# A change to a kernel

A Trainium2 kernel in Tile. Each change is traced through the code before it is run; then its result is given, and at the end why.

## The inputs

From the reference program:

~~~python
D_MODEL = 1024
BATCH = 1
SEQ = 512
DEPTH = 2
DEC_BATCH = 1
DEC_SEQ = 32
PAST_LEN = 128
CHUNK = 64
N_MIXERS = 2
N_CONV = (DEPTH + 1) // 2
N_ATTN = DEPTH // 2
N_HEADS = 8
HEAD_DIM = 64
V_DIM = 2 * HEAD_DIM
D_FF = 2816
CONV_WIDTH = 31
CONV_STATE = CONV_WIDTH - 1
Q_BLOCK = 128
EPS = 1e-6
FFN_RES = 0.5
kernel_name = "streaming_conformer_diffattn_hybrid"
_first_inputs = setup_inputs
~~~

The reference program's inputs, by name, type and shape:

~~~text
x_prompt: float32 [1, 512, 1024]
x_sample: float32 [1, 32, 1024]
cache_k: float32 [1, 1, 128, 16, 64]
cache_v: float32 [1, 1, 128, 8, 128]
state_conv: float32 [1, 1, 30, 1024]
ffn1_norm: float32 [2, 1024]
ffn1_w_gate: float32 [2, 1024, 2816]
ffn1_w_up: float32 [2, 1024, 2816]
ffn1_w_down: float32 [2, 2816, 1024]
mix_norm: float32 [2, 1024]
ffn2_norm: float32 [2, 1024]
ffn2_w_gate: float32 [2, 1024, 2816]
ffn2_w_up: float32 [2, 1024, 2816]
ffn2_w_down: float32 [2, 2816, 1024]
conv_w_pw1: float32 [1, 1024, 2048]
conv_b_pw1: float32 [1, 2048]
conv_w_dw: float32 [1, 31, 1024]
conv_b_dw: float32 [1, 1024]
conv_ln_g: float32 [1, 1024]
conv_ln_b: float32 [1, 1024]
conv_w_pw2: float32 [1, 1024, 1024]
conv_b_pw2: float32 [1, 1024]
attn_w_qkv: float32 [1, 1024, 3072]
attn_lambda_q1: float32 [1, 64]
attn_lambda_k1: float32 [1, 64]
attn_lambda_q2: float32 [1, 64]
attn_lambda_k2: float32 [1, 64]
attn_subln: float32 [1, 128]
attn_w_o: float32 [1, 1024, 1024]
final_norm: float32 [1024]
~~~

## The kernel

This version passes the check below. Parts that the changes do not touch are left out, as marked.

~~~python
import math
from contextlib import ExitStack
import concourse.bass as bass
import concourse.tile as tile
from concourse import mybir
from concourse._compat import with_exitstack
from concourse.masks import make_identity
F32 = mybir.dt.float32
F32R = mybir.dt.float32r
AF = mybir.ActivationFunctionType
ALU = mybir.AluOpType
AX = mybir.AxisListType
P = 128
NPR = 512
NSM = 32
T = NPR + NSM
HT = T // 2
DM = 1024
KD = DM // P
DFF = 2816
KF = DFF // P
NH = 8
PAST = 128
CW = 31
ST = CW - 1
UE = ST + NPR + ST + NSM
# ... lines 27 to 35 stand in the diff
V_FIN = 48
V_BPW1 = 56
V_BDW = 72
V_LNG = 80
# ... lines 40 to 47 left out
SCHED = {
    0: dict(s=((4.5, 6.5, 9), (5.5, 8.5, 16), (9.5, 15.5, 19), (20, 20, 27)), vt=13.5, pv=31,
            sm=(5.5, 11.5, 9.5, 15), n=((17.5, 22, 32.5), (34, 35.5, 46.5)), f=(3, 0, 1.5), w=(3, 0, 2.5)),
    1: dict(s=((6.5, 6.5, 10.5), (7, 9.5, 12), (9.5, 13, 19.5), (17, 23, 25)), vt=11.5, pv=31,
            sm=(7, 10.5, 14, 17), n=((19, 21, 30), (31, 38, 45)), f=(0, 1.5, 1.5), w=(0.5, 1, 4)),
    2: dict(s=((7, 7.5, 10), (8, 11.5, 14), (13, 13.5, 17), (12.5, 15.5, 17.5)), vt=9.5, pv=19.5,
# ... lines 54 to 65 left out
D_T = (0, 1, 2, 3)
P_T = (4, 5, 6, 7)
# ... lines 68 to 71 left out
def trunk_kernel(ctx, tc, xT, ckT, cv, stT, stP, wtp, vec, gu0, dn0, pw1, pw2, gu1, dn1,
                 gu2, dn2, qkv, wo, gu3, dn3, yT, kT, vT, cpT, csT):
    nc = tc.nc
    const = ctx.enter_context(tc.tile_pool(name="const", bufs=1))
    xp = ctx.enter_context(tc.tile_pool(name="xp", bufs=1))
    wraw = ctx.enter_context(tc.tile_pool(name="wraw", bufs=3))
    wsp = ctx.enter_context(tc.tile_pool(name="wsp", bufs=3))
    tp = ctx.enter_context(tc.tile_pool(name="tp", bufs=2))
    dr = ctx.enter_context(tc.tile_pool(name="dr", bufs=2, space=bass.MemoryType.DRAM))
    def f32(t):
        return t.bitcast(F32)
# ... lines 83 to 86 left out
    ones_d = const.tile([P, P], F32, name="ones_d")
# ... lines 88 to 97 left out
    lexp = const.tile([P, 2], F32, name="lexp")
    ngain = const.tile([P, V_FIN], F32, name="ngain")
    x = [xp.tile([P, T], F32, name=f"x{k}") for k in range(KD)]
    def vcol(c):
# ... lines 102 to 112 stand in the diff
        c = {"ring": ring, "ap": ap, "n": n, "uses": uses}
        rings[ring].append(c)
        return c
    def whole(c):
        items.append((len(units), None, 2))
        units.append({"chunk": c, "left": 2})
        return len(units) - 1
    def pair(pieces):
        for i in range(len(pieces)):
# ... lines 122 to 194 stand in the diff
        units[u].setdefault("pos", start)
# ... lines 196 to 208 stand in the diff
            nc.gpsimd.dma_start(out=c["t"].rearrange("p (a c) -> p a c", a=2), in_=c["add"], accum_op=ALU.add)
    def used(c):
        c["uses"] -= 1
        if c["uses"] == 0:
            load(c["ring"])
    def open_unit(u):
        hi = wsp.tile([P, WMAX], F32R, tag="whi", name="whi")
        lo = wsp.tile([P, WMAX], F32R, tag="wlo", name="wlo")
        units[u]["t"] = (hi, lo)
    def w_hi():
# ... lines 219 to 237 stand in the diff
    def at_unit():
        return items[pos["item"]][0] if pos["item"] < len(items) else len(units)
    def w_ahead(i):
        w_lo()
        while at_unit() <= min(i, len(units) - 1):
            w_split()
    def w_get(look=LOOK):
        i = pos["get"]
        pos["get"] += 1
# ... lines 247 to 275 stand in the diff
        wh, wl = hi[:, a:a + P], lo[:, a:a + P]
        for s in range(2):
            nc.tensor.matmul(out=ps[:, s, :HT], lhsT=wh, rhs=xh[:, s * HT:(s + 1) * HT],
                             start=first, stop=False)
        for s in range(2):
            nc.tensor.matmul(out=ps[:, s, :HT], lhsT=wh, rhs=xl[:, s * HT:(s + 1) * HT],
                             start=False, stop=False)
        for s in range(2):
            nc.tensor.matmul(out=ps[:, s, :HT], lhsT=wl, rhs=xh[:, s * HT:(s + 1) * HT],
                             start=False, stop=last)
    def pv(ps):
        return ps[:, :, :HT]
    xh, xl = {}, {}
    nst = {}
    def norm_tile(k, gc, split=True, sq=True):
        if split:
            h = xp.tile([P, T], F32R, tag=f"xh{k}", name=f"xh{k}")
            l = xp.tile([P, T], F32R, tag=f"xl{k}", name=f"xl{k}")
            nc.scalar.activation(out=h, in_=x[k], func=AF.Copy, scale=vcol(gc + k))
            nc.vector.scalar_tensor_tensor(out=l, in0=x[k], scalar=vcol(gc + k), in1=f32(h),
                                           op0=ALU.mult, op1=ALU.subtract)
            xh[k], xl[k] = h, l
        if sq:
            norm_sq(k)
    def norm_sq(k):
        if k == 0:
            nst["acc"] = tp.tile([P, T], F32, tag="acc", name="acc", bufs=1)
            nc.scalar.activation(out=nst["acc"], in_=x[k], func=AF.Square)
        else:
            sq = tp.tile([P, T], F32, tag="sq", name="sq", bufs=1)
            nc.scalar.activation(out=sq, in_=x[k], func=AF.Square)
            nc.vector.tensor_tensor(out=nst["acc"], in0=nst["acc"], in1=sq, op=ALU.add)
    xth, xtl = {}, {}
    def quarters(k, gc):
        h = xp.tile([P, T], F32R, tag=f"xh{k}", name=f"xh{k}")
        l = xp.tile([P, T], F32R, tag=f"xl{k}", name=f"xl{k}")
        g = vcol(gc + k)
        if k >= KD // 2:
            nc.scalar.activation(out=h, in_=x[k], func=AF.Copy, scale=g)
            nc.vector.scalar_tensor_tensor(out=l, in0=x[k], scalar=g, in1=f32(h), op0=ALU.mult, op1=ALU.subtract)
        else:
            d = tp.tile([P, T], F32, tag="u", name="xd")
            nc.vector.tensor_tensor(out=d[:, :HT], in0=x[k][:, :HT], in1=x[k][:, HT:], op=ALU.subtract)
            for c, src in ((slice(0, HT), x[k][:, :HT]), (slice(HT, T), d[:, :HT])):
                nc.scalar.activation(out=h[:, c], in_=src, func=AF.Copy, scale=g)
                nc.vector.scalar_tensor_tensor(out=l[:, c], in0=src, scalar=g, in1=f32(h[:, c]),
                                               op0=ALU.mult, op1=ALU.subtract)
        xh[k], xl[k] = h, l
# ... lines 324 to 330 stand in the diff
        nc.vector.scalar_tensor_tensor(out=t[:, 0:HT], in0=x[k][:, HT:], scalar=ng, in1=b[:, HT:],
                                       op0=ALU.mult, op1=ALU.add)
        nc.vector.scalar_tensor_tensor(out=t[:, HT:2 * HT], in0=x[k][:, :HT], scalar=ng, in1=t[:, 0:HT],
                                       op0=ALU.mult, op1=ALU.subtract)
        nc.vector.scalar_tensor_tensor(out=t[:, 2 * HT:], in0=t[:, HT:2 * HT], scalar=-1.0, in1=b[:, :HT],
                                       op0=ALU.mult, op1=ALU.subtract)
        h = hp.tile([P, 3 * HT], F32R, tag=f"xth{k}", name=f"xth{k}", bufs=1)
        l = hp.tile([P, 3 * HT], F32R, tag=f"xtl{k}", name=f"xtl{k}", bufs=1)
        nc.scalar.activation(out=h, in_=t, func=AF.Copy)
        nc.vector.tensor_tensor(out=l, in0=t, in1=f32(h), op=ALU.subtract)
        xth[k], xtl[k] = h, l
    QT = T // 4
    def quarter_sum(ps, lhs, src, first=True, last=True):
        for g in range(4):
            nc.tensor.matmul(out=ps[32 * g:32 * g + 32, 0:QT], lhsT=lhs[:, 0:32], rhs=src[:, g * QT:(g + 1) * QT],
                             start=first, stop=last)
    def quarter_bcast(ps, src):
        for g in range(4):
            nc.tensor.matmul(out=ps[:, g // 2, (g % 2) * QT:(g % 2 + 1) * QT], lhsT=selq[:, g, :], rhs=src,
                             start=True, stop=True)
    def keep_warm(ps, n):
        for _ in range(n):
            nc.tensor.matmul(out=ps[:, 0, 0:P], lhsT=ones_d, rhs=ones_m, start=True, stop=True)
    def quarter_rsqrt(dst, src, table):
        nc.scalar.activation(out=dst, in_=src, func=AF.Sqrt, bias=eps_t)
        if table is not None:
            nc.scalar.preload_act_table(table)
        nc.vector.reciprocal(out=dst, in_=dst)
    def norm_a(ps, srcs, table):
        for i, src in enumerate(srcs):
            quarter_sum(ps, ones_d, src, i == 0, i == len(srcs) - 1)
        nst["r4"] = tp.tile([P, QT], F32, tag="r4", name="r4", bufs=1)
        quarter_rsqrt(nst["r4"], ps[:, 0:QT], table)
# ... lines 364 to 367 left out
    def norm_c():
        nst["r"] = tp.tile([P, T], F32, tag="r", name="r", bufs=1)
        spread(nst["r"], nst["r4"])
    def norm_b(ps):
        quarter_bcast(ps, nst["r4"])
        nst["r"] = tp.tile([P, T], F32, tag="r", name="r", bufs=1)
        nc.scalar.activation(out=halves(nst["r"]), in_=pv(ps), func=AF.Copy)
    def split(src, h, l):
        nc.scalar.activation(out=h, in_=src, func=AF.Copy)
        nc.vector.tensor_tensor(out=l, in0=src, in1=f32(h), op=ALU.subtract)
# ... lines 378 to 380 left out
    def proj(ps, w, ks=range(KD)):
        cur[0] = w
        for k in ks:
            mm3(ps, w, k, xh[k], xl[k], k == 0, k == KD - 1)
    OPERAND = {"P1": (0, 0), "P5": (0, 1), "P2": (4, 0), "P3": (4, 1), "P7": ("t", 0), "P6": ("t", 1), "P4": ("t", 2)}
    def operand(kind, k):
        base, n = OPERAND[kind]
        h, l = (xth[k], xtl[k]) if base == "t" else (xh[base + k], xl[base + k])
        return h[:, n * HT:(n + 1) * HT], l[:, n * HT:(n + 1) * HT]
    def product(out, w, off, kind, first, last, ks):
        hi, lo = w
        for i, k in enumerate(ks):
            a = off + i * P
            bh, bl = operand(kind, k)
# ... lines 395 to 532 stand in the diff
            conv_body(alloc, next_gc, cp, dp)
    def conv_body(alloc, next_gc, cp, dp):
        NO = UE - ST
        WTB = 5
# ... lines 537 to 551 left out
        def pop(n):
            for _ in range(min(n, len(taps))):
                taps.pop(0)()
        def queue_taps(j):
            e = u_t[j]
            acc = []
# ... lines 558 to 682 left out
        def sums(j, first=False, last=False):
# ... lines 684 to 695 left out
        D, PT = D_T, P_T
# ... lines 697 to 740 left out
        sums(PT[3], last=True)
# ... lines 742 to 748 left out
        pr, pn = alloc(), alloc()
        keep_warm(pn, NFILL[1])
        for dst, src, p in ((rs, rs4, pr), (nb, nb4, pn)):
# ... lines 752 to 764 left out
        base = pos["get"]
# ... lines 766 to 804 left out
    def attn(mm, at, done):
        with tc.tile_pool(name="ap", bufs=1) as ap:
            attn_body(mm, at, done, ap)
    def attn_body(mm, at, done, ap):
        sc = 0.125
        st = {}
        oh, ol = {}, {}
        ev, late = [], []
        now = [0, 0, 0]
# ... lines 814 to 835 left out
        def rnorm():
            nst["r"] = tp.tile([P, T], F32, tag="r", name="r", bufs=1)
# ... lines 838 to 859 left out
        def fin_k(h):
# ... lines 861 to 866 left out
            ks = A("ks", [P, NSM], F32, 2)
# ... lines 868 to 887 left out
        def small(tag):
            return tp.tile([P, 2], F32, tag=tag, name=tag, bufs=3)
# ... lines 890 to 924 left out
        def atr(h, i):
# ... lines 926 to 933 left out
            src = p[:, :n * P].rearrange("q (b n) -> q b n", n=P)
# ... lines 935 to 937 left out
        def pvs(h):
# ... lines 939 to 942 left out
            for kb in range(4):
                q = slice(kb * P, NPR)
                ks = slice(kb * P, (kb + 1) * P)
# ... lines 946 to 994 left out
                nc.vector.tensor_copy(out=d["of"][:, NPR:T], in_=p[:, a * NSM:(a + 1) * NSM])
        def hn_s(h):
            d = st[h]
            d["sq"] = tp.tile([P, T], F32, tag="acc", name="sqo", bufs=1)
# ... lines 999 to 1062 left out
        def step():
# ... lines 1064 to 1082 left out
        for kr in (range(NH - 2), range(NH - 2, NH - 1), range(NH - 1, NH)):
            if kr[0] == NH - 1:
                run_due(10 ** 6)
            for o in range(2):
                for k in kr:
                    while k not in oh:
                        step()
                    need(("o", k))
                    mm3(ps2[o], w2[o], k, oh[k], ol[k], k == 0, k == NH - 1)
                    step()
        for o in range(KD):
            if o < 2:
                ps = ps2[o]
            else:
                ps = mm()
                w = w_get()
                for k in range(NH):
# ... lines 1100 to 1106 stand in the diff
            if o == 0:
                nc.scalar.preload_act_table(AF.Sqrt)
                nst["acc"] = tp.tile([P, T], F32, tag="acc", name="acc", bufs=1)
                nc.scalar.activation(out=nst["acc"], in_=x[o], func=AF.Square)
            else:
                sq = tp.tile([P, T], F32, tag="sq", name="sq", bufs=1)
# ... lines 1113 to 1134 stand in the diff
                t = yp.tile([P, T], F32, name=f"y{k}")
                q = nc.sync if k % 2 else nc.scalar
                for c in (range(2) if k == 0 else (None,)):
                    if c is None:
                        nc.vector.tensor_tensor(out=halves(t), in0=pv(pb), in1=halves(x[k]), op=ALU.mult)
                        q.dma_start(out=yT[:, k, :], in_=t)
                    else:
                        cs = slice(c * HT, (c + 1) * HT)
                        nc.vector.tensor_tensor(out=t[:, cs], in0=pb[:, c, :HT], in1=x[k][:, cs], op=ALU.mult)
                        (nc.sync, nc.scalar)[c].dma_start(out=yT[:, k, cs], in_=t[:, cs])
    with tc.manual_schedule():
        nc.scalar.preload_act_table(AF.Sqrt)
        def prologue():
            gates = rings["wr"][:2]
            for c in gates:
# ... lines 1150 to 1156 stand in the diff
                    nc.sync.dma_start(out=c["t"][:, a * P:b * P], in_=c["ap"][:, a * P:b * P])
            pieces = ((0, 1), (1, 2), (2, 4), (4, 8))
            for k in range(KD):
                nc.sync.dma_start(out=x[k], in_=xT[:, k, :])
                for a, b in pieces:
                    if a == k:
                        part(a, b)
# ... lines 1164 to 1175 stand in the diff
            nc.vector.memset(one_1, 1.0)
            nc.vector.memset(eps_t, EPS)
            nc.vector.memset(ones_m, 1.0 / P)
            nc.gpsimd.memset(selq, 0.0)
# ... lines 1180 to 1184 left out
                    p0 = 64 * a + 32 * c
                    nc.vector.tensor_copy(out=sel[p0:p0 + 32, 32 * a:32 * a + 32], in_=ident[p0:p0 + 32, p0:p0 + 32])
            nc.vector.tensor_scalar(out=ngain, in0=vecs[:, :V_FIN], scalar1=-1.0, scalar2=None, op0=ALU.mult)
            for k in range(KD):
# ... lines 1189 to 1202 stand in the diff
            nc.vector.tensor_tensor(out=lprod[:, 1:2], in0=vecs[0:64, V_LAM + 2:V_LAM + 3],
                                    in1=vecs[0:64, V_LAM + 3:V_LAM + 4], op=ALU.mult)
            nc.vector.tensor_scalar(out=subc, in0=vcol(V_SUB), scalar1=1.0 - LI, scalar2=None, op0=ALU.mult)
        def psum(n, shape, pool, tag, bufs):
# ... lines 1207 to 1230 stand in the diff
    a = w.reshape(k // P, P, m // P, P).transpose(2, 1, 0, 3).reshape(m // P, P, (k // P) * P)
    return a if order is None else a[np.asarray(order)]
def kernel(**inputs):
    import numpy as np
    import concourse.bacc as bacc
    from concourse.bass_utils import run_bass_kernel_spmd
    I = {n: np.asarray(v) for n, v in inputs.items()}
    def cols(v):
# ... lines 1239 to 1246 left out
    stp = np.concatenate([np.zeros((2, DM), np.float32), I["state_conv"][0, 0]], axis=0)
    stp = stp.reshape(8, 4, KD, P).transpose(3, 2, 1, 0)
    wd = I["conv_w_dw"][0].reshape(CW, KD, 4, 32)
# ... lines 1250 to 1265 left out
    pair = [i for j in range(KD) for i in (j + KD, j)]
# ... lines 1267 to 1271 left out
    pw2 = np.concatenate([w2[:, :512].reshape(4, 2, P, 512).transpose(0, 2, 1, 3).reshape(4, P, DM),
# ... lines 1273 to 1290 left out
    aps = {n: nc.dram_tensor(n, v.shape, mybir.dt.from_np(v.dtype), kind="ExternalInput").ap() for n, v in arr.items()}
    aps.update({n: nc.dram_tensor(n, s, F32, kind="ExternalOutput").ap() for n, s in outs.items()})
# ... lines 1293 to 1303 left out
~~~

## The check

Each version is built for the chip and then run in the instruction-level simulator with its race detector on. The run must end, and the outputs must be finite and agree with the reference within bounds. A version can fail by a data race, a semaphore race, a deadlock, NaN or inf, wrong values, a read of memory that it has not written, or a refusal by the build. The simulator fills memory that was never written with NaN and refuses most reads of bytes that still belong to an earlier tile. Tile gives a tile its slot at its first write; tiles of one tag take their slots in the order in which the code first writes them, while other ready work may be reordered; a deadlock over slots is found when the kernel is built. The race detector takes semaphore waits and drains, with what follows from them, as order. Queue order serves between TensorE's matmuls and transposes, except in the row-tile case below; on another engine it does not order a compute instruction's write after an earlier compute instruction's read, whatever the distance. It also counts as data races, when nothing orders them, two engines on one PSUM bank and 32-partition quadrant, reads included; two matmuls from different row tiles of one tiling mode into one bank and quadrant; and two Pool instructions in which different Q7 cores both read or both write the same 16 partitions, the cores being counted from each operand's start partition. A wait on an engine's compute instruction covers its earlier compute instructions. Most reads of SBUF or PSUM bytes last written under another tensor's name are refused, padding included.

## Change 1, to the kernel above

~~~diff
--- before.py
+++ after.py
@@ -27,9 +27,10 @@
 EPS = 1e-6
 LI = 0.8 - 0.6 * math.exp(-0.3)
 BIG = -float(2.0 ** 100)
-FCH = (8, 7, 7)
+FCH = (4, 4, 4, 4, 3, 3)
 QC = 512
 AHEAD = 4
+DLAG = 4
 V_F1 = 0
 V_MIX = 16
 V_F2 = 32
@@ -102,11 +103,13 @@
         return vecs[:, c:c + 1]
     WMAX = 1024
     RAWB, LOOK = 3, 2
-    rings = {"wr": [], "wu": [], "ws": []}
-    nload = {"wr": 0, "wu": 0, "ws": 0}
-    last_wu = [0]
+    rings = {"wr": [], "wd": [], "ws": []}
+    nload = {"wr": 0, "wd": 0, "ws": 0}
+    DEPTH = {"wd": 5, "ws": 3}
+    limit = {"wd": 0, "ws": 0}
     units, items = [], []
     pend_w = []
+    sums = {}
     pos = {"item": 0, "get": 0}
     ffn_pool = [None]
     def chunk(ring, ap, n, uses):
@@ -122,73 +125,86 @@
             items.append((len(units), i, 1))
         units.append({"pieces": pieces, "left": len(pieces)})
         return len(units) - 1
-    def plan_ffn(g, d):
-        jobs, m0 = [], 0
-        for n in FCH:
-            end = m0 + n
-            gate, up, both, dn = {}, {}, {}, []
-            for m in range(m0, end):
-                gate[m] = chunk("wr", g[2 * m], DM, 3 if m < m0 + 2 else 4)
-                up[m] = chunk("wu", g[2 * m + 1][:, QC:], QC, 1)
-                both[m] = chunk("ws", g[2 * m + 1], DM, 3)
-                both[m]["add"] = g[2 * m:2 * m + 2, :, :QC].rearrange("a p c -> p a c")
-            for o in range(KD):
-                dn.append(chunk("wr", d[o, :, m0 * P:end * P], n * P, 1 if o > 2 else 2))
-            a, b = m0, m0 + 1
-            order = [("P1", a), ("P1", b), ("P2", a), ("P2", b), ("P5", a), ("P5", b), ("P6", a), ("P7", a), ("P6", b),
-                     ("P4", a), ("P7", b), ("P3", a), ("P1", a + 2), ("P4", b), ("P2", a + 2), ("P3", b)]
-            for m in range(a + 2, end):
+    def layer_order(f, down):
+        order, m0 = [], 0
+        for c, n in enumerate(FCH):
+            a, b, end = m0, m0 + 1, m0 + n
+            if c == 0:
+                head = ("P1", "P5", "P2") if f else ("P1", "P2", "P5")
+                seq = [(kind, i) for kind in head + ("P6", "P7", "P4") for i in (a, b)]
+                seq += [("P3", a), ("P1", a + 2), ("P3", b), ("P2", a + 2)]
+                m = a + 2
+            else:
+                seq = [("P1", a), ("P2", a)]
+                m = a
+            for m in range(m, end):
                 more = m + 1 < end
-                order += [("P6", m), ("P5", m), ("P7", m), ("P1", m + 1) if more else ("D0", 0), ("P4", m),
-                          ("P2", m + 1) if more else ("D0", 1), ("P3", m)]
-            order += [("D0", 2), ("D1", 0), ("D1", 1), ("D1", 2)]
-            for o in range(3, KD):
-                order += [("D0", o), ("D1", o)]
-            ua, ub = whole(gate[a]), whole(gate[b])
-            wait = []
-            def flush():
-                if wait:
-                    u = pair([p for p, _ in wait])
-                    for h, (_, i) in enumerate(wait):
-                        jobs[i].update(unit=u, half=h)
-                    wait.clear()
-            for kind, i in order:
-                j = {"kind": kind, "i": i, "m0": m0, "n": n, "last": end == KF, "first": m0 == 0}
-                jobs.append(j)
-                if kind in ("D0", "D1"):
-                    j["ks"] = range(4) if kind == "D0" else range(4, n)
-                else:
-                    j["ks"] = range(4)
-                if kind in ("P1", "P2") and i in (a, b):
-                    j.update(unit=ua if i == a else ub, half=int(kind == "P2"))
-                elif kind in ("D0", "D1") and i > 2:
-                    if kind == "D0":
-                        flush()
-                        u = whole(dn[i])
-                    j.update(unit=u, half=int(kind == "D1"))
-                else:
-                    h = {"P1": 0, "P2": 1, "P4": 0, "P7": 0, "P5": 1, "D0": 0, "D1": 1}.get(kind)
-                    c = {"P1": gate, "P2": gate, "P4": up, "P5": both, "P7": both}.get(kind, {}).get(i)
-                    if kind in ("D0", "D1"):
-                        c = dn[i]
-                    cols = len(j["ks"]) * P
-                    wait.append(({"chunk": c, "half": h, "cols": cols, "sum": None if c else (kind, i)}, len(jobs) - 1))
-                    if len(wait) == 2:
-                        flush()
-                j["chunks"] = (gate.get(i), both.get(i))
-            flush()
+                seq += [("P6", m), ("P5", m), ("P7", m)] + [("P1", m + 1)] * more + [("P4", m)] + \
+                    [("P2", m + 1)] * more + [("P3", m)]
+            seq = [(kind, f, i, c) for kind, i in seq]
+            if c == 0 and f:
+                order += down[:4]
+                for i, s in enumerate(seq):
+                    order.append(s)
+                    if i < 4:
+                        order.append(down[4 + i])
+            elif c == 0:
+                order += seq
+            else:
+                step, nd = (len(seq) - DLAG) / (KD if end < KF else KD - 2), 0
+                for i, s in enumerate(seq):
+                    order.append(s)
+                    while nd < (KD if end < KF else KD - 2) and i + 1 >= DLAG + step * nd:
+                        order.append(down[nd])
+                        nd += 1
+                order += down[nd:]
+            down = [("D", f, o, c) for o in range(KD)]
             m0 = end
-        return jobs
+        return order, down
+    def plan_ffns(which):
+        order, down = [], []
+        for f in range(len(which)):
+            part, down = layer_order(f, down)
+            order += part
+        order += down
+        gate, up, both, jobs = {}, {}, {}, []
+        for kind, f, i, c in order:
+            g, d = which[f]
+            m0, n = sum(FCH[:c]), FCH[c]
+            j = {"kind": kind, "f": f, "i": i, "c": c, "m0": m0, "n": n, "cols": QC, "half": 0}
+            if kind == "D":
+                j["cols"] = n * P
+                src = chunk("wd", d[i, :, m0 * P:(m0 + n) * P], n * P, 1)
+            else:
+                if kind == "P1":
+                    gate[f, i] = chunk("wr", g[2 * i], DM, 4)
+                    both[f, i] = chunk("ws", g[2 * i + 1], DM, 3)
+                    both[f, i]["add"] = g[2 * i:2 * i + 2, :, :QC].rearrange("a p c -> p a c")
+                elif kind == "P4":
+                    up[f, i] = chunk("wd", g[2 * i + 1][:, QC:], QC, 1)
+                src = {"P1": gate, "P2": gate, "P4": up, "P5": both, "P7": both}.get(kind, {}).get((f, i))
+                j["half"] = int(kind in ("P2", "P5"))
+            j["src"] = src
+            jobs.append(j)
+        first = len(units)
+        for n in range(0, len(jobs), 2):
+            two = jobs[n:n + 2]
+            for h, j in enumerate(two):
+                j.update(unit=len(units), h=h)
+            pair([{"chunk": j["src"], "half": j["half"], "cols": j["cols"],
+                   "sum": (j["kind"], j["f"], j["i"])} for j in two])
+        return {"jobs": jobs, "gate": gate, "both": both, "unit": first, "end": len(units),
+                "limit": {r: len(rings[r]) for r in limit}}
     def add_rows(ap):
         for m in range(ap.shape[0]):
             whole(chunk("wr", ap[m], ap.shape[2], 1))
-    plans = []
-    for g, d, mid in ((gu0, dn0, (pw1, pw2)), (gu1, dn1, ()), (gu2, dn2, (qkv, wo)), (gu3, dn3, ())):
-        first = len(units)
-        jobs = plan_ffn(g, d)
-        plans.append({"jobs": jobs, "unit": first, "end": len(units)})
-        for w in mid:
-            add_rows(w)
+    plans = [plan_ffns([(gu0, dn0)])]
+    for w in (pw1, pw2):
+        add_rows(w)
+    plans.append(plan_ffns([(gu1, dn1), (gu2, dn2)]))
+    for w in (qkv, wo):
+        add_rows(w)
+    plans.append(plan_ffns([(gu3, dn3)]))
     start = 0
     for n, (u, h, k) in enumerate(items):
         items[n] = (u, h, start)
@@ -196,13 +212,13 @@
         start += k
     def load(ring):
         i = nload[ring]
-        if i >= (len(rings[ring]) if ring == "wr" else last_wu[0]):
+        if i >= (len(rings[ring]) if ring == "wr" else limit[ring]):
             return
         c = rings[ring][i]
         if ring == "wr":
             c["t"] = wraw.tile([P, WMAX], F32, tag="wr", name="wr")
         else:
-            c["t"] = ffn_pool[0].tile([P, c["n"]], F32, tag=ring, name=ring, bufs=3)
+            c["t"] = ffn_pool[0].tile([P, WMAX if ring == "ws" else QC], F32, tag=ring, name=ring, bufs=DEPTH[ring])
         nload[ring] += 1
         nc.sync.dma_start(out=c["t"][:, :c["n"]], in_=c["ap"])
         if ring == "ws":
@@ -219,19 +235,27 @@
         w_lo()
         if pos["item"] >= len(items):
             return
-        u = items[pos["item"]][0]
-        c = units[u]["chunk"]
-        open_unit(u)
-        n = c["n"]
-        nc.scalar.activation(out=units[u]["t"][0][:, :n], in_=c["t"][:, :n], func=AF.Copy)
-        pend_w.append((c, units[u]["t"]))
+        u, h, _ = items[pos["item"]]
+        if not h:
+            open_unit(u)
+        if h is None:
+            c = units[u]["chunk"]
+            n = c["n"]
+            src, (hi, lo) = c["t"][:, :n], (t[:, :n] for t in units[u]["t"])
+        else:
+            p = units[u]["pieces"][h]
+            n, c = p["cols"], p["chunk"]
+            src = sums.pop(p["sum"]) if c is None else c["t"][:, p["half"] * QC:p["half"] * QC + n]
+            hi, lo = (t[:, h * QC:h * QC + n] for t in units[u]["t"])
+        nc.scalar.activation(out=hi, in_=src, func=AF.Copy)
+        pend_w.append((c, src, hi, lo))
         pos["item"] += 1
     def w_lo():
         if pend_w:
-            c, (hi, lo) = pend_w.pop()
-            n = c["n"]
-            nc.vector.tensor_tensor(out=lo[:, :n], in0=c["t"][:, :n], in1=f32(hi[:, :n]), op=ALU.subtract)
-            used(c)
+            c, src, hi, lo = pend_w.pop()
+            nc.vector.tensor_tensor(out=lo, in0=src, in1=f32(hi), op=ALU.subtract)
+            if c is not None:
+                used(c)
     def w_split():
         w_hi()
         w_lo()
@@ -247,29 +271,13 @@
         w_ahead(i + look)
         units[i]["left"] = 0
         return units[i]["t"]
-    def prep_piece(sums):
-        u, h, _ = items[pos["item"]]
-        if h is None:
-            w_split()
-            return
-        if h == 0:
-            open_unit(u)
-        p = units[u]["pieces"][h]
-        n, c = p["cols"], p["chunk"]
-        src = sums[p["sum"]] if c is None else c["t"][:, p["half"] * QC:p["half"] * QC + n]
-        hi, lo = (t[:, h * QC:h * QC + n] for t in units[u]["t"])
-        nc.scalar.activation(out=hi, in_=src, func=AF.Copy)
-        nc.vector.tensor_tensor(out=lo, in0=src, in1=f32(hi), op=ALU.subtract)
-        if c is not None:
-            used(c)
-        pos["item"] += 1
-    def prep_to(limit, sums):
+    def prep_to(at_most):
         w_lo()
         while pos["item"] < len(items):
             u, h, at = items[pos["item"]]
-            if at > limit or h in (None, 0) and u >= 3 and units[u - 3]["left"]:
+            if h is None or at > at_most or h == 0 and u >= 3 and units[u - 3]["left"]:
                 break
-            prep_piece(sums)
+            w_split()
     def mm3(ps, w, c, xh, xl, first, last):
         hi, lo = w
         a = c * P
@@ -324,7 +332,7 @@
     def quarter_sums(k, gc):
         hp = ffn_pool[0]
         k4 = k + KD // 2
-        b = hp.tile([P, T], F32, tag="xg", name="xg", bufs=1)
+        b = tp.tile([P, T], F32, tag="g", name="xg")
         nc.scalar.activation(out=b, in_=x[k4], func=AF.Copy, scale=vcol(gc + k4))
         t = hp.tile([P, 3 * HT], F32, tag="xt", name="xt", bufs=1)
         ng = ngain[:, gc + k:gc + k + 1]
@@ -395,138 +403,140 @@
             for z, (wt, b) in enumerate(((hi, bh), (hi, bl), (lo, bh))):
                 nc.tensor.matmul(out=out, lhsT=wt[:, a:a + P], rhs=b, start=first and k == 0 and z == 0,
                                  stop=last and k == 3 and z == 2, skip_group_check=True)
-    def ffns(alloc, which, prologue=None):
-        with tc.tile_pool(name="hp", bufs=1) as hp:
+    def ffns(plan, which, prologue=None):
+        with tc.tile_pool(name="hp", bufs=1) as hp, \
+             tc.tile_pool(name="pf", bufs=1, space=bass.MemoryType.PSUM) as pf:
             ffn_pool[0] = hp
-            last_wu[0] = nload["wu"] + KF * len(which)
+            limit.update(plan["limit"])
             if prologue is None:
-                for _ in range(3):
-                    load("ws")
-                    load("wu")
+                for ring, n in DEPTH.items():
+                    for _ in range(n):
+                        load(ring)
             else:
                 prologue()
-            sched, tail = {}, []
-            sums = {}
-            jobs = []
-            for p, gc, done, last in which:
-                jobs += [dict(j, gc=gc, done=done, end=last, ready=n > 0) for n, j in enumerate(p["jobs"])]
-            n0 = 0
-            for w, (p, *_) in enumerate(which):
-                one_ffn(alloc, hp, jobs[n0:n0 + len(p["jobs"])], units[p["unit"]]["pos"], sums, sched, n0,
-                        w == 0)
-                n0 += len(p["jobs"])
-                pos["get"] = p["end"]
-            for j in sorted(sched):
-                for f in sched[j]:
-                    f()
-    def one_ffn(alloc, hp, jobs, base, sums, sched, n0, entry):
-        at = {(j["kind"], j["i"]): n0 + n for n, j in enumerate(jobs) if j["kind"][0] == "P"}
-        hh, hl = {}, {}
+            ffn_body(hp, pf, plan, which)
+            pos["get"] = plan["end"]
+    def ffn_body(hp, pf, plan, which):
+        jobs = plan["jobs"]
+        base = units[plan["unit"]]["pos"]
+        at = {(j["kind"], j["f"], j["i"], j["c"]): n for n, j in enumerate(jobs)}
+        hid = {}
         st = {}
-        def task(n, f):
-            sched.setdefault(n, []).append(f)
-        def part(tag, m):
-            return hp.tile([P, HT], F32, tag=tag, name=tag, bufs=2)
-        def copy_out(tag, m):
-            t = st[tag, m] = part(tag, m)
-            nc.scalar.activation(out=t, in_=st["q", m][:, 0, :HT], func=AF.Copy)
-        def gate_a(m):
-            st["g", m] = tp.tile([P, T], F32, tag="g", name="g")
-            nc.vector.tensor_tensor(out=st["g", m][:, :HT], in0=st["y", m], in1=st.pop(("e1", m)), op=ALU.add)
-        def up_b(m):
-            st["u", m] = tp.tile([P, T], F32, tag="u", name="u")
-            nc.vector.tensor_tensor(out=st["u", m][:, HT:], in0=st["q", m][:, 1, :HT], in1=st.pop(("e3", m)), op=ALU.add)
-        def up_a(m):
-            nc.scalar.activation(out=st["u", m][:, :HT], in_=st["q", m][:, 0, :HT], func=AF.Copy)
-        def up_r(m):
-            u = st["u", m]
-            nc.vector.tensor_tensor(out=u, in0=u, in1=nst["r"], op=ALU.mult)
-        def gate_b(m):
-            g = st["g", m]
-            nc.vector.tensor_tensor(out=g[:, HT:], in0=st["q", m][:, 1, :HT], in1=st.pop(("e2", m)), op=ALU.add)
-            nc.vector.tensor_tensor(out=g, in0=g, in1=nst["r"], op=ALU.mult)
-            nc.scalar.activation(out=g, in_=g, func=AF.Silu)
-        def hidden(m, k):
-            g = st["g", m]
-            nc.vector.scalar_tensor_tensor(out=g, in0=g, scalar=-1.0, in1=st.pop(("u", m)), op0=ALU.mult, op1=ALU.mult)
-            hh[k] = hp.tile([P, T], F32R, tag=f"hh{k}", name=f"hh{k}")
-            nc.scalar.activation(out=hh[k], in_=g, func=AF.Copy)
-        def hidden_lo(m, k):
-            hl[k] = hp.tile([P, T], F32R, tag=f"hl{k}", name=f"hl{k}")
-            nc.vector.tensor_tensor(out=hl[k], in0=st.pop(("g", m)), in1=f32(hh[k]), op=ALU.subtract)
-        def sum_tile(kind, m):
-            t = sums[kind, m] = hp.tile([P, QC], F32, tag=f"s{kind}", name=f"s{kind}", bufs=2)
-            return t
-        def add(kind, m, a, b, release):
-            nc.vector.tensor_tensor(out=sum_tile(kind, m), in0=a(), in1=b(), op=ALU.add)
-            for c in release:
-                used(c)
-        for (kind, m), n in at.items():
-            if kind != "P1":
-                continue
-            j = next(x for x in jobs if x["kind"] == "P1" and x["i"] == m)
-            gate, up = j["chunks"]
-            a = {k: at[k, m] for k in ("P1", "P2", "P3", "P4", "P5", "P6", "P7")}
-            def lo(c):
-                return lambda: c["t"][:, :QC]
-            def hi(c):
-                return lambda: c["t"][:, QC:]
-            def s(kind, m=m):
-                return lambda: sums[kind, m]
-            for t, kind, x0, x1, rel in ((a["P6"] - AHEAD, "P6", hi(up), lo(gate), (up, gate)),
-                                         (a["P7"] - AHEAD + 1, "P3", s("P6"), hi(gate), (gate,))):
-                task(max(t, n0), lambda kind=kind, m=m, x0=x0, x1=x1, rel=rel: add(kind, m, x0, x1, rel))
-            k = m - j["m0"]
-            for t, fn in ((a["P1"] + 1, lambda m=m: copy_out("e1", m)), (a["P2"] + 1, lambda m=m: gate_a(m)),
-                          (a["P6"] + 1, lambda m=m: copy_out("e2", m)), (a["P7"] + 1, lambda m=m: copy_out("e3", m)),
-                          (max(a["P7"], a["P5"]) + 2, lambda m=m: up_b(m)), (a["P4"] + 1, lambda m=m: up_a(m)),
-                          (a["P4"] + 2, lambda m=m: up_r(m)), (a["P3"] + 1, lambda m=m: gate_b(m)),
-                          (a["P3"] + 2, lambda m=m, k=k: hidden(m, k)), (a["P3"] + (3 if k + 1 < j["n"] else 2), lambda m=m, k=k: hidden_lo(m, k))):
-                task(t, fn)
-        if entry:
-            for k in range(KD // 2):
-                task(n0 + k, lambda k=k: quarter_sums(k, jobs[0]["gc"]))
-        def evict(o, job):
-            ps = st.pop(("d", o))
-            if job["last"] and job["end"] is not None and o == KD - 1:
-                job["end"](o, ps)
+        sched = {}
+        def task(n, f, late=False):
+            sched.setdefault(max(n, 0), ([], []))[late].append(f)
+        def ptile(tag):
+            if tag == "y":
+                return pf.tile([P, 512], F32, tag="py", name="py", bufs=2)
+            return pf.tile([P, 2, 512], F32, tag="p" + tag, name="p" + tag, bufs=2 if tag == "q" else 1)
+        def block(f, m, c, k):
+            a = {kind: at[kind, f, m, c] for kind in ("P1", "P2", "P3", "P4", "P5", "P6", "P7")}
+            gate, both = plan["gate"][f, m], plan["both"][f, m]
+            b = {}
+            def part(n):
+                b[n] = hp.tile([P, HT], F32, tag="e", name="e", bufs=6)
+                nc.scalar.activation(out=b[n], in_=st["q", f, m][:, 0, :HT], func=AF.Copy)
+            def gate_a():
+                b["g"] = tp.tile([P, T], F32, tag="g", name="g")
+                nc.vector.tensor_tensor(out=b["g"][:, :HT], in0=st["y", f, m][:, :HT], in1=b["e1"], op=ALU.add)
+            def up_b():
+                b["u"] = tp.tile([P, T], F32, tag="u", name="u")
+                nc.vector.tensor_tensor(out=b["u"][:, HT:], in0=st["q", f, m][:, 1, :HT], in1=b["e3"], op=ALU.add)
+            def up_a():
+                nc.scalar.activation(out=b["u"][:, :HT], in_=st["q", f, m][:, 0, :HT], func=AF.Copy)
+            def up_r():
+                nc.vector.tensor_tensor(out=b["u"], in0=b["u"], in1=nst["r"], op=ALU.mult)
+            def gate_b():
+                g = b["g"]
+                nc.vector.tensor_tensor(out=g[:, HT:], in0=st["q", f, m][:, 1, :HT], in1=b["e2"], op=ALU.add)
+                nc.vector.tensor_tensor(out=g, in0=g, in1=nst["r"], op=ALU.mult)
+            def silu():
+                nc.scalar.activation(out=b["g"], in_=b["g"], func=AF.Silu)
+            def prod():
+                nc.vector.scalar_tensor_tensor(out=b["g"], in0=b["g"], scalar=-1.0, in1=b["u"],
+                                               op0=ALU.mult, op1=ALU.mult)
+            def hidden():
+                t = f"{4 * (c % 2) + k}"
+                b["h"], b["l"] = (hp.tile([P, T], F32R, tag=z + t, name=z + t) for z in ("hh", "hl"))
+                nc.scalar.activation(out=b["h"], in_=b["g"], func=AF.Copy)
+            def hidden_lo():
+                nc.vector.tensor_tensor(out=b["l"], in0=b["g"], in1=f32(b["h"]), op=ALU.subtract)
+                hid[f, m] = b["h"], b["l"]
+            def total(kind, x0, x1, c1, c0=None):
+                t = sums[kind, f, m] = hp.tile([P, QC], F32, tag="s", name="s", bufs=3)
+                nc.vector.tensor_tensor(out=t, in0=x0, in1=x1, op=ALU.add)
+                b[kind] = t
+                for x_ in (c0, c1):
+                    if x_ is not None:
+                        used(x_)
+            task(a["P6"] - AHEAD, lambda: total("P6", both["t"][:, QC:], gate["t"][:, :QC], gate, both))
+            task(a["P3"] - AHEAD - 1, lambda: total("P3", b["P6"], gate["t"][:, QC:], gate))
+            task(a["P1"] + 1, lambda: part("e1"))
+            task(max(a["P3"], a["P1"] + 1) + 1, gate_a)
+            task(a["P6"] + 1, lambda: part("e2"))
+            task(a["P7"] + 1, lambda: part("e3"))
+            task(max(a["P7"], a["P5"]) + 2, up_b)
+            task(a["P4"] + 1, up_a)
+            task(a["P4"] + 2, up_r, True)
+            task(a["P3"] + 1, gate_b)
+            for z, fn in enumerate((silu, prod, hidden, hidden_lo)):
+                task(a["P3"] + (2 + z if m < KF - 1 else 1 + z // 2), fn, True)
+        def evict(j):
+            o, (gc, done, end) = j["i"], which[j["f"]]
+            ps = st.pop(("d", j["f"], o, j["c"]))
+            last = j["c"] == len(FCH) - 1
+            if last and end is not None and o == KD - 1:
+                end(o, ps, ptile("y"))
                 return
             nc.vector.scalar_tensor_tensor(out=halves(x[o]), in0=pv(ps), scalar=0.5, in1=halves(x[o]),
                                            op0=ALU.mult, op1=ALU.add)
-            if job["last"]:
-                job["done"](o)
-        for n, job in enumerate(jobs):
-            n += n0
-            prep_now(n, n0, base, sums, sched)
-            kind, i = job["kind"], job["i"]
-            u = units[job["unit"]]
-            w, off = u["t"], job["half"] * QC
-            if n == n0 + 4:
-                norm_a(alloc()[:, 0, :], [nst["acc"]], AF.Silu)
-                norm_c()
-            if kind in ("D0", "D1"):
-                if kind == "D0":
-                    st["d", i] = alloc()
-                hi, lo = w
-                for c, k in enumerate(job["ks"]):
-                    mm3(st["d", i], (hi[:, off:], lo[:, off:]), c, hh[k], hl[k], k == 0, k == job["n"] - 1)
-                if kind == "D1":
-                    task(n + 1, lambda i=i, job=job: evict(i, job))
+            if last:
+                done(o)
+        def norm():
+            norm_a(ptile("y"), [nst["acc"]], AF.Silu)
+            norm_c()
+        for f in range(len(which)):
+            for c, n in enumerate(FCH):
+                for k in range(n):
+                    block(f, sum(FCH[:c]) + k, c, k)
+            if f:
+                task(at["D", f - 1, KD - 1, len(FCH) - 1] + 3, norm)
+        for n, j in enumerate(jobs):
+            if j["kind"] == "D":
+                task(n + 1, lambda j=j: evict(j))
+        for k in range(KD // 2):
+            task(k, lambda k=k: quarter_sums(k, which[0][0]))
+        task(4, norm)
+        for n, j in enumerate(jobs):
+            now, late = sched.pop(n, ((), ()))
+            for fn in now:
+                fn()
+            prep_to(base + n + AHEAD)
+            for fn in late:
+                fn()
+            kind, f, i = j["kind"], j["f"], j["i"]
+            u = units[j["unit"]]
+            hi, lo = u["t"]
+            off = j["h"] * QC
+            if kind == "D":
+                ps = st["d", f, i, j["c"]] = ptile("d")
+                for k in range(j["n"]):
+                    hh, hl = hid[f, j["m0"] + k]
+                    mm3(ps, (hi[:, off:], lo[:, off:]), k, hh, hl, k == 0, k == j["n"] - 1)
             else:
                 if kind == "P1":
-                    st["q", i] = alloc()
+                    st["q", f, i] = ptile("q")
+                elif kind == "P2":
+                    st["y", f, i] = ptile("y")
                 if kind == "P2":
-                    if (i - job["m0"]) % 2 == 0:
-                        st["yy"] = alloc()
-                    st["y", i] = st["yy"][:, (i - job["m0"]) % 2, :HT]
-                q = st["q", i]
-                out = {"P2": st.get(("y", i)), "P5": q[:, 1, :HT], "P3": q[:, 1, :HT]}.get(kind, q[:, 0, :HT])
-                product(out, w, off, kind, kind in ("P1", "P2", "P5"), kind in ("P4", "P2", "P3"), job["ks"])
+                    out = st["y", f, i][:, :HT]
+                else:
+                    out = st["q", f, i][:, int(kind in ("P5", "P3")), :HT]
+                product(out, u["t"], off, kind, kind in ("P1", "P2", "P5"), kind in ("P4", "P2", "P3"), range(4))
             u["left"] -= 1
-    def prep_now(n, n0, base, sums, sched):
-        for f in sched.pop(n, ()):
-            f()
-        prep_to(base + n - n0 + AHEAD, sums)
+        for n in sorted(sched):
+            for fn in sched[n][0] + sched[n][1]:
+                fn()
     def conv(alloc, next_gc):
         with tc.tile_pool(name="cp", bufs=1) as cp, \
              tc.tile_pool(name="dp", bufs=1, space=bass.MemoryType.DRAM) as dp:
@@ -1100,7 +1110,7 @@
                     mm3(ps, w, k, oh[k], ol[k], k == 0, k == NH - 1)
             nc.vector.tensor_tensor(out=halves(x[o]), in0=pv(ps), in1=halves(x[o]), op=ALU.add)
             done(o)
-    def final(al):
+    def final():
         def gain(o):
             nc.scalar.activation(out=x[o], in_=x[o], func=AF.Copy, scale=vcol(V_FIN + o))
         def done(o):
@@ -1113,22 +1123,22 @@
                 nc.scalar.activation(out=sq, in_=x[o], func=AF.Square)
                 nc.vector.tensor_tensor(out=nst["acc"], in0=nst["acc"], in1=sq, op=ALU.add)
             gain(o)
-        def last(o, ps):
-            pn = al()
-            quarter_sum(pn[:, 0, :], ones_d, nst["acc"], True, False)
+        def last(o, ps, pn):
+            quarter_sum(pn, ones_d, nst["acc"], True, False)
             sq = tp.tile([P, T], F32, tag="sq", name="sq", bufs=1)
             for c in range(2):
                 cs = slice(c * HT, (c + 1) * HT)
                 nc.vector.scalar_tensor_tensor(out=x[o][:, cs], in0=ps[:, c, :HT], scalar=0.5, in1=x[o][:, cs],
                                                op0=ALU.mult, op1=ALU.add)
                 nc.scalar.activation(out=sq[:, cs], in_=x[o][:, cs], func=AF.Square)
-            quarter_sum(pn[:, 0, :], ones_d, sq, False, True)
+            quarter_sum(pn, ones_d, sq, False, True)
             nst["r4"] = tp.tile([P, QT], F32, tag="r4", name="r4", bufs=1)
-            quarter_rsqrt(nst["r4"], pn[:, 0, 0:QT], None)
+            quarter_rsqrt(nst["r4"], pn[:, 0:QT], None)
             gain(o)
-        ffns(al, [(plans[3], V_F2 + KD, done, last)])
-        with tc.tile_pool(name="yp", bufs=1) as yp:
-            pb = al()
+        ffns(plans[2], [(V_F2 + KD, done, last)])
+        with tc.tile_pool(name="yp", bufs=1) as yp, \
+             tc.tile_pool(name="psc", bufs=1, space=bass.MemoryType.PSUM) as pp:
+            pb = pp.tile([P, 2, 512], F32, name="pb")
             keep_warm(pb, NFIN)
             quarter_bcast(pb, nst["r4"])
             for k in range(KD):
@@ -1150,7 +1160,8 @@
                 c["t"] = wraw.tile([P, WMAX], F32, tag="wr", name="wr")
             for u in range(2):
                 open_unit(u)
-            pos["item"] = nload["wr"] = 2
+            pos["item"] = 4
+            nload["wr"] = 2
             nc.sync.dma_start(out=vecs[:, :V_HEAD], in_=vec[:, :V_HEAD])
             def part(a, b):
                 for c in gates:
@@ -1164,12 +1175,13 @@
                 if k == 5:
                     load("ws")
             load("ws")
-            load("wu")
-            load("wu")
+            load("wd")
+            load("wd")
             nc.sync.dma_start(out=vecs[:, V_HEAD:], in_=vec[:, V_HEAD:])
             load("wr")
             load("ws")
-            load("wu")
+            for _ in range(3):
+                load("wd")
             make_identity(nc, ident)
             nc.vector.memset(ones_d, 1.0 / DM)
             nc.vector.memset(ones_e, 1.0 / P)
@@ -1189,14 +1201,17 @@
                 quarters(k, V_F1)
                 for a, b in pieces:
                     if a == k:
-                        c = slice(a * P, b * P)
-                        for u in range(2):
-                            nc.scalar.activation(out=units[u]["t"][0][:, c], in_=gates[u]["t"][:, c], func=AF.Copy)
-                        for u in range(2):
-                            nc.vector.tensor_tensor(out=units[u]["t"][1][:, c], in0=gates[u]["t"][:, c],
-                                                    in1=f32(units[u]["t"][0][:, c]), op=ALU.subtract)
+                        hi, lo = units[a // 4]["t"]
+                        for z in range(2):
+                            c = slice(a % 4 * P + z * QC, (a % 4 + b - a) * P + z * QC)
+                            nc.scalar.activation(out=hi[:, c], in_=gates[z]["t"][:, a * P:b * P], func=AF.Copy)
+                        for z in range(2):
+                            c = slice(a % 4 * P + z * QC, (a % 4 + b - a) * P + z * QC)
+                            nc.vector.tensor_tensor(out=lo[:, c], in0=gates[z]["t"][:, a * P:b * P],
+                                                    in1=f32(hi[:, c]), op=ALU.subtract)
                 norm_sq(k)
             for c in gates:
+                used(c)
                 used(c)
             nc.vector.tensor_tensor(out=lprod[:, 0:1], in0=vecs[0:64, V_LAM:V_LAM + 1],
                                     in1=vecs[0:64, V_LAM + 1:V_LAM + 2], op=ALU.mult)
@@ -1207,24 +1222,21 @@
             def f():
                 return pool.tile(shape, F32, tag=tag, name=tag, bufs=bufs)
             return f
+        def between(o):
+            quarters(o, V_F1 + KD)
+            norm_sq(o)
+            if o >= KD // 2:
+                quarter_sums(o - KD // 2, V_F1 + KD)
+        ffns(plans[0], [(V_F1, lambda o: norm_tile(o, V_MIX), None)], prologue)
         with tc.tile_pool(name="psa", bufs=4, space=bass.MemoryType.PSUM) as pp:
-            al = psum(4, [P, 2, 512], pp, "a", 4)
-            def between(o):
-                quarters(o, V_F1 + KD)
-                norm_sq(o)
-                if o >= KD // 2:
-                    quarter_sums(o - KD // 2, V_F1 + KD)
-            ffns(al, [(plans[0], V_F1, lambda o: norm_tile(o, V_MIX), None)], prologue)
-            conv(al, V_F2)
-            ffns(al, [(plans[1], V_F2, between, None), (plans[2], V_F1 + KD, lambda o: norm_tile(o, V_MIX + KD), None)])
+            conv(psum(4, [P, 2, 512], pp, "a", 4), V_F2)
+        ffns(plans[1], [(V_F2, between, None), (V_F1 + KD, lambda o: norm_tile(o, V_MIX + KD), None)])
         def into_ffn(o):
             quarters(o, V_F2 + KD)
             norm_sq(o)
         with tc.tile_pool(name="psb", bufs=2, space=bass.MemoryType.PSUM) as pp:
             attn(psum(2, [P, 2, 512], pp, "m", 2), psum(4, [P, 512], pp, "t", 4), into_ffn)
-        with tc.tile_pool(name="psc", bufs=4, space=bass.MemoryType.PSUM) as pp:
-            al = psum(4, [P, 2, 512], pp, "c", 4)
-            final(al)
+        final()
 def _stripes(w, order=None):
     import numpy as np
     k, m = w.shape
~~~

### Trace

1. The hunks, in diff order.
 - Constants: FCH becomes six chunks (4,4,4,4,3,3), and DLAG=4 is new.
 - Rings: "wu" becomes "wd" (5 deep, QC columns wide). `limit` and a global `sums` are new.
 - Planning: `layer_order` and `plan_ffns` replace `plan_ffn`, and two FFNs may share one job list.
 - `load`, `w_hi`, `w_lo`, `prep_to`: all items, halves included, go through one pending low part.
 - `quarter_sums`: b moves from hp tag xg to tp tag g.
 - `ffns`/`ffn_body`: new PSUM pool pf (py 2, pq 2, pd 1), tags e and s, and new task times.
 - `final`: takes pn from py, and pb from its own pool.
 - Prologue: the first gates are split into units 0 and 1 in the new layout, with two `used` calls each.
 - Top level: psa now surrounds only conv.

2. Sizes. FCH sums to 22 = KF. In hp, before: xg 2176, xt 3264, xth/xtl 26112, ws 12288, wu 6144, hh/hl 34816, parts 6528, sums 8192, which makes 99520 B. After: xt 3264, xth/xtl 26112, ws 12288, wd 10240, hh/hl 34816 (tags 0..7), e 6×1088=6528, s 6144, which makes 99392 B. No growth. PSUM pf: py 2×1 bank, pq 2×2, pd 1×2, total 8 of 8 banks. psa, psb and psc open only when pf is closed. The matmul outputs are 272 fp32 columns, inside one bank. This closes.

3. Do the planned jobs cover everything? For c=0, n=4: P1,P2,P5,P6,P7,P4 for 0 and 1, then P3(0),P1(2),P3(1),P2(2), then the loop for m=2,3. For c=5: P1,P2 of block 19, then 19,20,21, with six D jobs inside and two after. Per FFN there are 154 P and 48 D jobs, 202 in all, so every pair has two pieces. D needs at most 4·128=512 columns, the half width. Closed.

4. Do the prologue splits match the units? Items 0..3 are P1(0),P1(1),P2(0),P2(1). Unit 0 therefore holds the first halves of gates 0 and 1 and unit 1 their second halves. The code takes `units[a // 4]` and destination column `a % 4 * P + z * QC`. For (4,8): unit 1, columns 0..511 and 512..1023. `pos["item"] = 4` agrees. Each gate has 4 uses: two are taken here and two by the totals. Closed.

5. Are the sums written before they are split? For f=0, block 0: P6 is job 6 and P3 job 12. The P6 total runs at 6-4=2, and item 6 is split in `prep_to(base + 2 + 4)`, after the `now` tasks. The P3 total runs at 7 and item 12 is split at 8. The pop in `w_hi` occurs after both, while `b["P6"]` still names the tile for the second total. Ring wd is filled in job order and used in that order. Closed.

6. Across the two layers: D0..D3, P1a, D4, P1b, D5, P5a, D6, P5b, D7, P2a. P1 and P5 read xh[0..3], written by evictions at n+1, the last of them before P1a. P2 reads xh[4..7], and the eviction of D7 runs at P2a before the product. The reads are covered.

7. Tag py has two slots. Who takes them? In f=0 the head is ("P1","P2","P5"), so jobs 0,1 are P1(0),P1(1), jobs 2,3 are P2(0),P2(1), and job 4 is P5(0). `elif kind == "P2": st["y", f, i] = ptile("y")` gives y(0) at job 2 and y(1) at job 3. Both slots are then held.

8. When is y(0) released? Its only reader is `gate_a`: `in0=st["y", f, m][:, :HT]`. It is queued by `task(max(a["P3"], a["P1"] + 1) + 1, gate_a)`. With a["P3"]=12 and a["P1"]=0 that is job 13. For block 1, a["P3"]=14 gives job 15. Neither slot has had its reader issued before job 13.

9. Does anything ask for a third py before job 13? `task(4, norm)` runs `norm_a(ptile("y"), [nst["acc"]], AF.Silu)` ahead of job 4. Its first write is `quarter_sum(ps, ones_d, src, ...)` on TensorE. That write needs the slot of y(0) or y(1), and their last reads stand nine and eleven jobs later in the code.

10. Can those reads run first? The FFN code is inside `with tc.manual_schedule():`, so it is emitted in the order written. The norm matmul waits for a slot that `gate_a` on VectorE frees. VectorE meets the `reciprocal` of `quarter_rsqrt` before `gate_a`, and that reads the Sqrt result of the norm matmul's PSUM. The loop is: norm matmul → gate_a release → reciprocal ahead of it on VectorE → Sqrt → norm matmul. The Trainium skill describes the VectorE queue as strict FIFO, so gate_a cannot overtake. On TensorE the later products likewise stand behind the norm matmul. No line between jobs 3 and 4 frees a py tile; `quarter_sums` and `part("e1")` read x and pq only. This follows to a cycle.

11. Is the same met later? In the joint plan, norm for f=1 is at D7+3. P2a is D7+1 and P2b is D7+2, both before the norm, while their gate_a follow P3. The same shortage recurs. Between ordinary blocks it does not: P2(m+2) comes after P3(m)+1, so at most y(m) and y(m+1) are live.

12. Remaining places. `gate_a` is inserted before `gate_b` at the same job, so g's first half is written before it is used. Tag e keeps e1 longer: blocks 0 and 1 hold e1,e2,e3 each, six tiles for six slots, and block 2's e1 at job 14 comes after e1(0) was read at 13. While they are live, the y tiles and the norm take separate banks, so no shared bank arises from them. `last` takes its py after all the gates are done. DVE reads at most one PSUM operand in each new instruction, and the lo/hi copies are in SBUF.

13. Weighing. Values, space, unit layout and ring order close. The third py tile at job 4 is asked for on every schedule that keeps the written order, before its slots can be released. It is the first thing met, during the first FFN. The forecast is a deadlock over PSUM slots of tag py, most likely found when the kernel is built.

Verdict before the run: it deadlocks (chance of passing: 4 in 100).

### Result

The version deadlocked.

~~~text
DeadlockException: Deadlock detected!
Tile ws_388 (needed by I-389, InstDMACopy from kernel.py::223) is waiting for a slot of tag 'ws' (without tag= or offset=, a tile's tag is its name) of pool 'hp' (bufs=3); all of that tag's slots are held by ws_125, ws_130, ws_140.
Tile py_371 (needed by I-372, InstMatmult from kernel.py::353) is waiting for a slot of tag 'py' (without tag= or offset=, a tile's tag is its name) of pool 'pf' (bufs=2); all of that tag's slots are held by py_331, py_358.
If the tiles on a line above must be live at the same time, raise bufs= for their tag or give some of them another tag.
  line 1305, in kernel: with tile.TileContext(nc) as tc:
~~~

## Trying a fix

Steps 7 to 11 found it. py_331 and py_358 are the y tiles of blocks 0 and 1; py_371 is the norm's, first written by matmul I-372. ws_388 likely waits on weight splits behind the same VectorE stall. The first two blocks of each FFN need gate_a before the norm.

~~~diff
--- before.py
+++ after.py
@@ -473,5 +473,5 @@
             task(a["P3"] - AHEAD - 1, lambda: total("P3", b["P6"], gate["t"][:, QC:], gate))
             task(a["P1"] + 1, lambda: part("e1"))
-            task(max(a["P3"], a["P1"] + 1) + 1, gate_a)
+            task(max(a["P2" if c == 0 and k < 2 else "P3"], a["P1"] + 1) + 1, gate_a)
             task(a["P6"] + 1, lambda: part("e2"))
             task(a["P7"] + 1, lambda: part("e3"))
~~~

gate_a now runs at jobs 3 and 4, in job 4 queued before the norm; in the second layer at D7+2 and D7+3, again before it. The new risk is tag g, two slots: moving every block would put block 2's gate_a at 16, before hidden_lo(0) at 17. Left at 23, it fits. The xg tiles of quarter_sums are released in time. Tag e only loosens. A fault hidden behind the first remains possible. Chance of passing: 84 in 100.

The patched version passed the check.

The run confirms that queueing `gate_a` from P2 for the first two blocks removes the deadlock, and that no second fault was hidden for the check; the patched version was not run on a chip. The patch cures the fault. It gives up little of the change: both `g` slots are held from jobs 3 and 4, not 13 and 15. The same line mends the later norm. That ws_388 was a knock-on fits the pass.

## Why change 1 failed

The rule is that, when all slots of a tag are held, the last reader of the slot that the next request takes must not stand in its queue behind work that waits for that request. It rests on `with tc.manual_schedule():` and on the in-order VectorE queue, which together close the wait.

Before the change, y(0) and y(1) shared one tile, `st["yy"]`, of a tag with four slots. With q(0) and q(1) they held three, and the norm took the fourth. `gate_a` also stood at `a["P2"] + 1`.

On a chip. The build stops while the instructions are being ordered, so no program exists and nothing reaches a chip.

The trace in hindsight. Steps 7 to 10 decided it. Step 5 is false in "The pop in `w_hi` occurs after both": the P6 sum is popped in job 2's `prep_to`, before the P3 total at job 7. `b["P6"]` keeps the tile reachable, so its conclusion stands. The trace did not foresee the ws_388 wait. Step 11's second shortage, at D7+3 in the joint plan, was never reached in the failing version, because the build stopped on the first. The patched version lacks it, since its `gate_a` runs at D7+2 and D7+3, ahead of `norm`. The pass also settles the doubts over space, unit layout and coverage for the lines that the patch left alone.

To carry over. When a change gives a pool tag a fixed number of slots shared by different users, list the job at which each tile is first written and last read. Check that every request that finds no free slot, such as a norm's, comes after a release in the written order, or that the releasing reader waits behind nothing that depends on the request.
